# A change to a kernel

A Trainium2 kernel in raw Bass. Each change is traced through the code before it is run; then its result is given, and at the end why.

## The inputs

From the reference program:

~~~python
D_MODEL = 1024
BATCH = 1
SEQ = 512
DEPTH = 1
N_HEADS = 16
N_KV_HEADS = 2
GROUP = N_HEADS // N_KV_HEADS
HEAD_DIM = 64
WINDOW = 128
BLOCK = 128
ATTN_SCALE = 1.0 / math.sqrt(HEAD_DIM)
NEG_INF = -1e30
POOL_WINDOWS = (2, 4, 8, 16)
N_POOL_GROUPS = len(POOL_WINDOWS)
POOL_GROUP = 128
POOL_W = N_POOL_GROUPS * POOL_GROUP
Q_W = N_HEADS * HEAD_DIM
KV_W = N_KV_HEADS * HEAD_DIM
IN_W = Q_W + 2 * KV_W + POOL_W + 2 * D_MODEL
SPLITS = (Q_W, Q_W + KV_W, Q_W + 2 * KV_W, Q_W + 2 * KV_W + POOL_W, Q_W + 2 * KV_W + POOL_W + D_MODEL)
PEER_HEADS = 8
N_KEYS = 128
N_EXPERTS = N_KEYS * N_KEYS
D_KEY = 256
D_HALF = D_KEY // 2
PEER_TOPK = 16
PEER_CHUNK = 128
EPS = 1e-5
MIX_WIDTH = D_MODEL
ATTN_WIDTH = MIX_WIDTH // 2
ATTN_HEADS = ATTN_WIDTH // HEAD_DIM
SGU_WIDTH = MIX_WIDTH - ATTN_WIDTH
SGU_GROUP_DIM = 64
SGU_GROUPS = SGU_WIDTH // SGU_GROUP_DIM
SGU_CHUNK = 128
DILATED_PATTERNS = ((128, 1), (512, 4), (2048, 16))
BLOCK_Q = 128
ROPE_THETA = 500000.0
def setup_inputs(seed=0):
    out = dict(first_inputs(seed))
    for name, value in second_inputs(seed + 1).items():
        if name != "x":
            out[name + "_2"] = value
    return out
def setup_inputs(seed=0):
    import zlib
    import numpy as np
    out = dict(_drawn_inputs(seed))
    spreads = {}
    factors = {'attn_sinks': 5.386, 'sgu_ln_gain_2': 6.123, 'sgu_ln_bias_2': 33.727}
    for name, (base, spread) in spreads.items():
        noise = np.random.default_rng([zlib.crc32(name.encode()), seed]).standard_normal(out[name].shape)
        drawn = base * np.exp(spread * noise) if base else spread * noise
        out[name] = __import__('jax').numpy.asarray(drawn.astype(out[name].dtype))
    for name, factor in factors.items():
        out[name] = (out[name] * factor).astype(out[name].dtype)
    return out
~~~

## The kernel

This version passes the check below. Parts that the changes do not touch are left out, as marked.

~~~python
from contextlib import ExitStack
import numpy as np
import concourse.bass as bass
from concourse import mybir
BF16, F32, F32R, I32, U32 = mybir.dt.bfloat16, mybir.dt.float32, mybir.dt.float32r, mybir.dt.int32, mybir.dt.uint32
ALU, ACT, AX = mybir.AluOpType, mybir.ActivationFunctionType, mybir.AxisListType
P = 128
SEQ, D = 512, 1024
TILES = SEQ // P
CHUNKS = D // P
ITEM = 2048
RAW, SPLIT = 3, 3
HEADS, KV_HEADS, DH = 16, 2, 64
Q_W, KV_W, POOL_W = HEADS * DH, KV_HEADS * DH, 512
WINDOWS = (2, 4, 8, 16)
PAD = 16
EPS1 = 1e-5
SCALE = DH ** -0.5
MASKED = -1e30
PHEADS, KEYS, TOPK = 8, 128, 16
# ... lines 21 to 23 left out
J = 4
# ... lines 25 to 30 left out
HEADS2, W2 = 8, 512
EPS2, LN_EPS = 1e-6, 1e-5
ROT_HALF = 8
FF = 2816
FF_CHUNKS = FF // P
FF_PARTS = (12, 10)
def value_order():
    late, spilled = list(range(EARLY, GROUPS)), list(range(SPILLED))
    order = list(range(SPILLED, EARLY))
    while late or spilled:
        if late:
            order.append(late.pop(0))
        if spilled and len(spilled) >= len(late):
# ... lines 44 to 50 stand in the diff
        ("g_post_ffn", 1024)]
def spans(table):
    at, out = 0, {}
    for name, width in table:
# ... lines 55 to 57 left out
class Engine:
    def __init__(self, sem):
        self.sem, self.count, self.waited, self.steps = sem, 0, {}, []
    def do(self, build, *after, tell=True):
        waits = []
        for sem, value in after:
            if self.waited.get(id(sem), 0) < value:
                self.waited[id(sem)] = value
                waits.append((sem, value))
        self.steps.append((waits, build, tell))
        if tell:
            self.count += 1
            return (self.sem, self.count)
    def start_dma(self, build, sem, total, *after):
        self.do(lambda: build().then_inc(sem, 16), *after, tell=False)
        return (sem, total)
    def run(self, eng):
        for waits, build, tell in self.steps:
# ... lines 76 to 80 left out
class Slot:
    def __init__(self, ap):
        self.ap, self.free = ap, ()
# ... lines 84 to 89 stand in the diff
def build(nc, t, out):
    col, n_col = spans(COLUMNS)
    tab, n_tab = spans(TABLES)
    row, n_row = spans(ROWS)
    with ExitStack() as ctx:
# ... lines 95 to 97 left out
        top = [base]
        def fixed(name, shape, dt=F32):
            size = int(np.prod(shape)) * 4
            tensor = nc.alloc_sbuf_tensor_at(name, [P] + shape, dt, offset=top[0])
            top[0] += -(-size // 32) * 32
            return tensor
        columns = fixed("columns", [n_col])
        tables = fixed("tables", [n_tab])
        v_sink_rows = fixed("v_sink_rows", [144])
# ... lines 107 to 113 stand in the diff
        area_size = nc.sbuf_usable_end - area
        def place(name, at, shape, dt=F32):
            assert at % 32 == 0 and at + int(np.prod(shape)) * 4 <= area_size, (name, area_size)
            return nc.alloc_sbuf_tensor_at(name, [P] + shape, dt, offset=area + at)
        def column(name, c=None):
            s = col[name]
            return columns[:, s] if c is None else columns[:, s.start + c:s.start + c + 1]
        def table(name):
# ... lines 122 to 127 stand in the diff
            return pe.do(lambda: T.matmul(o, l, r, start=start, stop=stop), *after, tell=tell)
        def mm3(o, l, r, start, stop, *after, tell=False):
            mm(o, l[0], r[0], start, False, *after)
            mm(o, l[0], r[1], False, False)
            return mm(o, l[1], r[0], False, stop, tell=tell)
        def turn(o, i, *after, tell=False):
            return pe.do(lambda: T.transpose(o, i, ident), *after, tell=tell)
        def activation(o, i, f, *after, **kw):
            return act.do(lambda: A.activation(o, i, f, **kw), *after)
        def tt_op(eng, builder, o, a, b, op, *after):
            return eng.do(lambda: builder.tensor_tensor(o, a, b, op), *after)
        def vv(o, a, b, op, *after):
            return tt_op(dve, V, o, a, b, op, *after)
        def vs(o, a, s1, op0, *after, s2=None, op1=ALU.bypass):
            return dve.do(lambda: V.tensor_scalar(o, a, s1, s2, op0, op1), *after)
        def stt(o, a, s, b, op0, op1, *after):
            return dve.do(lambda: V.scalar_tensor_tensor(out=o, in0=a, scalar=s, in1=b, op0=op0, op1=op1), *after)
        def split(high, low, x, *after, low_on=None):
            h = activation(high, x, ACT.Copy, *after)
            eng, builder = low_on or (pool, G)
            return h, tt_op(eng, builder, low, x, high.bitcast(F32), ALU.subtract, h, *after)
        small_sem, x_sem = sem("small_loaded"), [sem(f"x_loaded_{n}") for n in range(TILES)]
        for n in range(TILES):
            src = t["x"][n * P:(n + 1) * P, :]
            sp.start_dma(lambda n=n, src=src: S.dma_start(resid[:, n, :], src), x_sem[n], 16)
        smalls = [(columns[:, :], t["columns"]), (tables[:, :], t["tables"]),
                  (v_sink_rows[:, :], t["rows"][0:1, 0:144].to_broadcast([P, 144]))]
        for dst, src in smalls:
            act.start_dma(lambda dst=dst, src=src: A.dma_start(dst, src), small_sem, 0)
        small = (small_sem, 16 * len(smalls))
        x_in = [(x_sem[n], 16) for n in range(TILES)]
        b_v_row, sink_row = v_sink_rows[:, 0:128], v_sink_rows[:, 128:144]
        items = []
# ... lines 161 to 165 left out
        def load_item(n):
# ... lines 167 to 170 left out
            sp.start_dma(lambda: S.dma_start(raw_items[r][:, 0:width], items[n]), raw_sem[r], 0, *raw_free[r])
        def split_item(n):
# ... lines 173 to 176 left out
            there = (raw_sem[r], 16 * (n // RAW + 1))
# ... lines 178 to 209 left out
        for at, g in enumerate(ORDER):
            items += v_items(g)
            if at + AHEAD < GROUPS and ORDER[at + AHEAD] >= EARLY:
                items += u_items(ORDER[at + AHEAD])
# ... lines 214 to 232 stand in the diff
            chunks = [4] * (k_items - 1) + [k_last]
            def products(bank, kk, tile, w, there):
                for c in range(chunks[kk]):
                    first, last = kk == 0 and c == 0, kk == k_items - 1 and c == chunks[kk] - 1
# ... lines 237 to 250 left out
            out_banks = [banks.next() for _ in range(TILES)]
            for kk in range(k_items):
                n, w, there = take()
                dones = [products(out_banks[tile], kk, tile, w, there) for tile in range(TILES)]
# ... lines 255 to 265 stand in the diff
                    if 0 <= step - k < count:
                        stages[k](step - k)
        def rms_stages(src, width, eps, srcs_ready, extra=(), on_scalar=False):
            def square(tile):
# ... lines 270 to 278 left out
                made["var"] = vs(stats[:, 4 + tile:5 + tile], stats[:, tile:tile + 1], 1.0 / width, ALU.mult, a,
                                 s2=eps, op1=ALU.add)
            def root(tile, var):
# ... lines 282 to 290 stand in the diff
            def scale(tile):
                inv = root(tile, var[tile])
                s = normed.next()
                on_way[tile] = s, activation(s.ap[:, 0:width], src(tile), ACT.Copy, inv, *s.free,
# ... lines 295 to 368 stand in the diff
                masked = stt(s.ap[:, 2 * b:2 * b + 2, 0:n],
                             bank.ap.rearrange("p (h k) -> p h k", h=2)[:, :, 0:n], SCALE, mask,
                             ALU.mult, ALU.add, done, *s.free)
# ... lines 372 to 378 stand in the diff
            x = state[u]
            s, st, n = x["s"], x["st"], x["n"]
# ... lines 381 to 385 left out
        def probabilities(u):
            x = state[u]
            s, st, n = x["s"], x["st"], x["n"]
            total, sink_e, inv = (st.ap[:, k, :] for k in (1, 2, 3))
# ... lines 390 to 395 left out
        def turn_probabilities(u):
            x = state[u]
# ... lines 398 to 404 stand in the diff
                x["c"] = activation(pt.ap[:, kb, :], bank.ap, ACT.Copy, done, *pt.free)
                bank.free = (x["c"],)
# ... lines 407 to 474 stand in the diff
            made["ya", c] = activation(ya[:, c, :], bank, ACT.Copy, done, attended)
            return made["ya", c]
        feature_major(ot, 8, ya_finish)
        ot_read = (pe.sem, pe.count)
# ... lines 479 to 493 stand in the diff
            a_items = take()
            halves = {}
            for kind, bias in (("a", "b_ga"), ("p", "b_gp")):
                n, w, there = a_items if kind == "a" else take()
                for e in range(2):
                    c = 2 * pair + e
                    bank = banks.next()
                    for k in range(CHUNKS):
                        done = mm3(bank.ap, tuple(h[:, k * 256 + e * P:k * 256 + (e + 1) * P] for h in w),
                                   tuple(h[:, k, :] for h in xt), k == 0, k == CHUNKS - 1, *there, *bank.free,
                                   tell=(k == CHUNKS - 1))
# ... lines 505 to 509 left out
            n, w, there = take()
            for e in range(2):
                c = 2 * pair + e
                bank = banks.next()
                for k in range(4):
                    done = mm3(bank.ap, tuple(h[:, k * 256 + e * P:k * 256 + (e + 1) * P] for h in w),
                               tuple(h[:, k, :] for h in ypt), k == 0, k == 3, *there, *y_ready, *bank.free,
                               tell=(k == 3))
# ... lines 518 to 525 left out
        x_ready = ga.free
        added = {}
        def residual_add(half):
            def finish(tile, bank, done):
                r = resid[:, tile, half * 512:(half + 1) * 512]
                added[tile] = vv(r, r, bank, ALU.add, done)
                return added[tile]
            return finish
# ... lines 534 to 540 stand in the diff
        sub_keys = place("sub_keys", 24576, [2 * PHEADS, KEYS])
        query = Ring([place(f"query_{n}", 32768 + n * 2048, [SEQ])[:, :] for n in range(2)])
        key_score = Ring([place(f"key_score_{n}", 36864 + n * 2048, [TILES, KEYS])[:, :, :] for n in range(2)])
# ... lines 544 to 576 left out
        def top16(v, i, x, *after):
            a = dve.do(lambda: V.max(v[:, 0:8], x), *after)
            dve.do(lambda: V.max_index(i[:, 0:8], v[:, 0:8], x), a)
            b = dve.do(lambda: V.match_replace(x, v[:, 0:8], x, LOWEST), (dve.sem, dve.count))
# ... lines 581 to 599 left out
        spill = nc.dram_tensor("spilled_hidden", [SPILLED, P, J * SEQ], F32, kind="Internal").ap()
# ... lines 601 to 604 left out
        def hidden_steps(g, j, ring):
# ... lines 606 to 622 left out
            if j == J - 1 and g < SPILLED:
# ... lines 624 to 626 left out
                st = act.start_dma(lambda: A.dma_start(spill[g], src), spill_sem[k], spills[k], a)
# ... lines 628 to 632 left out
        def reload_hidden(g):
# ... lines 634 to 637 left out
            there = act.start_dma(lambda: A.dma_start(dst, spill[g]), reload_sem[k], reloads[k], *slot.free,
# ... lines 639 to 643 left out
        for tile in range(TILES):
            def half(x, which):
                return x[:, tile, :, :].rearrange("p (h two) k -> p two h k", two=2)[:, which, :, :]
            a = vv(cand[:, :, :].rearrange("p h (a b) -> p h a b", a=TOPK),
                   half(top_v, 0).unsqueeze(3).to_broadcast([P, PHEADS, TOPK, TOPK]),
                   half(top_v, 1).unsqueeze(2).to_broadcast([P, PHEADS, TOPK, TOPK]), ALU.add, keys_done,
                   (dve.sem, dve.count))
# ... lines 651 to 660 left out
            for which, at, dst, f in ((0, a_f, first, fa), (1, b_f, second, fb)):
                flat = at.rearrange("p h k -> p (h k)")
                x = vv(same[:, :, :], iota_k, flat.unsqueeze(2).to_broadcast([P, PAIRS, TOPK]), ALU.is_equal, f,
                       as_float, (dve.sem, dve.count))
# ... lines 665 to 675 left out
            for k, src in enumerate((first, second, gate_w)):
                done = turn(bank.ap[:, k * P:(k + 1) * P], src.rearrange("p h k -> p (h k)"), looked, y, *bank.free,
                            tell=(k == 2))
# ... lines 679 to 682 left out
        chosen = (dve.sem, dve.count)
        gates = nc.dram_tensor("expert_gates", [GATE_CHUNKS, KEYS, KEYS, GATE_T], F32, kind="Internal").ap()
        staged = Ring([place(f"staged_{n}", 24576 + n * 16384, [KEYS, GATE_T])[:, :, :] for n in range(2)])
        hot_i, hot_high, hot_low = (
            Ring([place(f"{name}_{n}", 57344 + (at + n) * 2048, [4, KEYS], F32R)[:, :, :] for n in range(depth)])
            for name, at, depth in (("hot_i", 0, 4), ("hot_j_high", 4, 3), ("hot_j_low", 7, 3)))
        stored_sem = [sem(f"gates_stored_{n}") for n in range(2)]
# ... lines 690 to 697 stand in the diff
                return
            tok = 4 * quad
# ... lines 700 to 723 left out
        steps, between = early_steps(), len(early) * CHUNKS
# ... lines 725 to 755 left out
        gates_built = (pe.sem, pe.count)
# ... lines 757 to 763 left out
        def load_gates(at):
# ... lines 765 to 769 left out
            gate_there[g] = (s, act.start_dma(lambda: A.dma_start(s.ap, src), gate_sem[at % 2], 16 * (at // 2 + 1),
# ... lines 771 to 815 left out
        experts_done = (pe.sem, pe.count)
        row_sem = [sem(f"row_loaded_{n}") for n in range(4)]
        def load_row(name, first, last, at, k, *after):
            width = row[last].stop - row[first].start
            dst = place(name, at, [width])
            src = t["rows"][0:1, row[first].start:row[last].stop].to_broadcast([P, width])
            return dst, act.start_dma(lambda: A.dma_start(dst[:, :], src), row_sem[k], 16, *after)
# ... lines 823 to 825 left out
        var = {}
        def final_square(tile):
            square(tile)
            var[tile] = made["var"]
        def final_scale(tile):
# ... lines 831 to 837 stand in the diff
        pos_i = place("pos_i", 65536, [TILES], I32)
        pos_f = place("pos_f", 65568, [TILES])
# ... lines 840 to 850 left out
        masks_in = act.start_dma(lambda: A.dma_start(times_never[:, :], t["dilated_masks"]), masks_sem, 16, *x_ready)
# ... lines 852 to 863 left out
        for part in (part1, part2, part3):
# ... lines 865 to 877 left out
        u_gate = place("u_gate", 24576, [TILES, W2])
# ... lines 879 to 897 left out
        for tile in range(TILES):
# ... lines 899 to 903 left out
            after = (made["qk", 0, tile], made["qk", 1, tile], rope_ready, (dve.sem, dve.count))
# ... lines 905 to 908 left out
        for which, dst in ((0, q2t), (1, k2t)):
# ... lines 910 to 921 left out
        projected = (pe.sem, pe.count)
# ... lines 923 to 925 left out
        o2 = place("o2", 0, [TILES, W2])
# ... lines 927 to 929 left out
        def scores2(u):
            tile, c = units2[u]
            n = (tile + 1) * P
# ... lines 933 to 939 stand in the diff
            state[u] = dict(s=score2.next(), st=stat2.next(), n=n, banks=two)
        def maximum2(u):
# ... lines 942 to 949 left out
        def exponents2(u):
            x = state[u]
            s, n = x["s"], x["n"]
            for par in range(2):
                x["e"] = activation(s.ap[:, par, 0:n], s.ap[:, par, 0:n], ACT.Exp, x["m"],
                                    bias=x["st"].ap[:, 0, par:par + 1])
# ... lines 956 to 964 left out
        def turn_probabilities2(u):
            x = state[u]
# ... lines 967 to 973 stand in the diff
                x["c"] = activation(pt.ap[:, par, 0:n], bank.ap[:, 0:n], ACT.Copy, done, *pt.free)
                bank.free = (x["c"],)
            s.free = (done,)
# ... lines 977 to 983 stand in the diff
                    done = mm(bank.ap[:, par * DH:(par + 1) * DH], x["pt"].ap[:, par, kb * P:(kb + 1) * P],
                              v2[:, kb, head * DH:(head + 1) * DH], kb == 0, kb == tile, x["c"],
# ... lines 986 to 991 left out
            made["o2", tile] = o
# ... lines 993 to 1012 left out
        def gain(tile):
            v = v_gate[:, tile, :]
            b = stt(v, v, stats[:, 8 + tile:9 + tile], ln_rows[:, 0:W2], ALU.mult, ALU.mult, made["deviation"],
# ... lines 1016 to 1022 stand in the diff
            made["gated"] = stt(u, bank.ap[:, 0:256].rearrange("p (n f) -> p n f", n=TILES), column("b_spatial", g), u,
                                ALU.add, ALU.mult, done, *(made[id(u_gate), k] for k in range(TILES)))
            bank.free = (made["gated"],)
        gating = [lambda: centre(0), lambda: centre(1), lambda: centre(2), lambda: centre(3), deviation,
# ... lines 1027 to 1039 stand in the diff
        x_ready = made["normed"]
        y2 = place("y2", 0, [TILES, D])
        turned_all = (pe.sem, pe.count)
        g_pm, g_pm_in = load_row("g_post_mix_row", "g_post_mix", "g_post_mix", 61440, 2, attended2, attended2_d,
                                 turned_all)
        def y_finish(half):
            def finish(tile, bank, done):
# ... lines 1047 to 1051 left out
        out_done = (pe.sem, pe.count)
# ... lines 1053 to 1055 left out
        def add_stages(y, gain, gain_in, srcs_ready):
            square, root = rms_stages(y, D, EPS2, srcs_ready, on_scalar=True)
            var = {}
            def stats_of(tile):
                square(tile)
                var[tile] = made["var"]
            def add(tile):
                added[tile] = add_normed(y(tile), gain, gain_in, tile, root(tile, var[tile]))
# ... lines 1064 to 1070 stand in the diff
        down = place("down", 49152, [TILES, D])
        act_g = Ring([place(f"act_g_{n}", 65536 + n * 2048, [SEQ])[:, :] for n in range(4)])
        normed_done = (*x_ready, (pe.sem, pe.count), (dve.sem, dve.count))
# ... lines 1074 to 1077 left out
        for part, chunks in enumerate(FF_PARTS):
            for pair in range(chunks // 2):
                silu = []
                for kind in range(2):
                    n, w, there = take()
# ... lines 1083 to 1116 left out
            ff_free = ((pe.sem, pe.count),)
            x_ready = keep_x
        out_sem = sem("out_stored")
        down_in = dict(added)
        def store(tile):
            sp.start_dma(lambda: S.dma_start(out[tile * P:(tile + 1) * P, :], resid[:, tile, :]), out_sem, 0,
                         added[tile])
        in_turn(add_stages(lambda n: down[:, n, :], g_pf, g_pf_in, lambda n: (down_in[n],)) + [store])
        sp.do(None, (out_sem, 16 * TILES), *all_stored, *(made["spilled", g] for g in range(SPILLED)), tell=False)
# ... lines 1126 to 1128 left out
        def _(e):
            sp.run(e)
        @block.scalar
        def _(e):
            act.run(e)
        @block.vector
        def _(e):
            dve.run(e)
        @block.gpsimd
        def _(e):
            pool.run(e)
# ... lines 1140 to 1146 stand in the diff
    out = []
    for c in range(c0, c1, 512):
# ... lines 1149 to 1152 left out
def lay_out(i):
    w_in = i["w_in"][0]
    k0, v0 = Q_W, Q_W + KV_W
# ... lines 1156 to 1167 stand in the diff
    items += row_items(i["w_o"][0], 0, D)
    items += column_items(i["w_query"][0], 0, 2048)
# ... lines 1170 to 1172 left out
    gate, up = column_items(i["w_gate_2"][0], 0, FF), column_items(i["w_up_2"][0], 0, FF)
    at = 0
    for chunks in FF_PARTS:
# ... lines 1176 to 1180 left out
    for n, x in enumerate(items):
        weights[n, :, :x.shape[1]] = x
# ... lines 1183 to 1190 stand in the diff
    rows = [b[v0:p0], i["attn_sinks"][0], i["ln_final_g"], i["post_mix_norm_2"][0], i["sgu_ln_gain_2"][0],
            i["sgu_ln_bias_2"][0], i["post_ffn_norm_2"][0]]
# ... lines 1193 to 1212 left out
    count = np.minimum(np.arange(1, PAD + 1)[None, :], np.array(WINDOWS)[:, None]).astype(np.float32)
    freq = np.float32(500000.0) ** (-np.arange(0, 16, 2, dtype=np.float32) / np.float32(16))
    every = lambda r: np.broadcast_to(np.asarray(r, np.float32).reshape(1, -1), (P, np.size(r)))
    parts = [np.eye(P), every(np.arange(P)), every(np.arange(TOPK)), np.where(near, 0.0, MASKED), every(1 / count),
             every(freq)]
    masks = [times, np.where(times > 0, 0.0, MASKED)]
    return tuple(np.ascontiguousarray(np.concatenate(x, axis=1).astype(np.float32)) for x in (parts, masks))
# ... lines 1220 to 1231 left out
~~~

## The check

Each version is built for the chip and then run in the instruction-level simulator with its race detector on. The run must end, and the outputs must be finite and agree with the reference within bounds. A version can fail by a data race, a semaphore race, a deadlock, NaN or inf, wrong values, a read of memory that it has not written, or a refusal by the build. The simulator fills memory that was never written with NaN and refuses most reads of bytes that still belong to an earlier tile.

## Change 1, to the kernel above

~~~diff
--- before.py
+++ after.py
@@ -44,7 +44,7 @@
             order.append(spilled.pop(0))
     return order
 ORDER = value_order()
-COLUMNS = [("b_q", 8), ("b_k", 2), ("b_pool", 4), ("b_ga", 8), ("b_gp", 8), ("g_mix", 8), ("g_ffn", 8),
+COLUMNS = [("b_q", 8), ("b_k", 1), ("b_pool", 4), ("b_ga", 8), ("b_gp", 8), ("g_mix", 8), ("g_ffn", 8),
            ("pool_scale", 4), ("g_pre_mix", 8), ("g_out", 8), ("g_pre_ffn", 8), ("b_spatial", 8)]
 TABLES = [("ident", 128), ("iota", 128), ("iota_k", 16), ("window_mask", 256), ("inv_count", 64), ("inv_freq", 8)]
 ROWS = [("b_v", 128), ("sinks", 16), ("g_final", 1024), ("g_post_mix", 1024), ("ln_gain", 512), ("ln_bias", 512),
@@ -84,6 +84,10 @@
 class Ring:
     def __init__(self, aps):
         self.slots, self.n = [Slot(a) for a in aps], 0
+    def part(self, first, last):
+        ring = Ring([])
+        ring.slots = self.slots[first:last]
+        return ring
     def next(self):
         self.n += 1
         return self.slots[(self.n - 1) % len(self.slots)]
@@ -107,7 +111,10 @@
         neg_sinks = fixed("neg_sinks", [HEADS])
         stats = fixed("stats", [16])
         resid = fixed("resid", [TILES, D])
-        xt = (fixed("xt_high", [CHUNKS, SEQ], F32R), fixed("xt_low", [CHUNKS, SEQ], F32R))
+        xt_low_at = top[0]
+        xt_low, xt_high = fixed("xt_low", [CHUNKS, SEQ], F32R), fixed("xt_high", [CHUNKS, SEQ], F32R)
+        xt = (xt_high, xt_low)
+        xt_gained = nc.alloc_sbuf_tensor_at("xt_gained", [P, CHUNKS, SEQ], F32, offset=xt_low_at)
         raw_items = [fixed(f"raw_{n}", [ITEM]) for n in range(RAW)]
         split_items = [(fixed(f"high_{n}", [ITEM], F32R), fixed(f"low_{n}", [ITEM], F32R)) for n in range(SPLIT)]
         area = top[0]
@@ -122,6 +129,7 @@
             return tables[:, tab[name]]
         ident = table("ident")
         banks = Ring([ctx.enter_context(nc.psum_tensor(f"bank_{n}", [P, 512], F32))[:, :] for n in range(8)])
+        attn_banks, fill_banks = banks.part(0, 6), banks.part(6, 8)
         pe, act, dve, pool, sp = (Engine(sem(n)) for n in ("pe_done", "act_done", "dve_done", "pool_done", "sp_done"))
         V, A, T, G, S = nc.vector, nc.scalar, nc.tensor, nc.gpsimd, nc.sync
         def mm(o, l, r, start, stop, *after, tell=False):
@@ -214,19 +222,25 @@
         for n in range(peer_at, n_w):
             items.append(w_all[n])
         start_stream()
-        def feature_major(x, chunks, finish):
+        def feature_major(*args):
+            for _ in feature_steps(*args, banks):
+                pass
+        def feature_steps(x, chunks, finish, ring):
             for pair in range(chunks // 2):
                 n, w, there = take()
                 k = x_chunks(x)
                 for e in range(2):
-                    bank = banks.next()
+                    bank = ring.next()
                     for c in range(k):
                         done = mm3(bank.ap, tuple(h[:, c * 256 + e * P:c * 256 + (e + 1) * P] for h in w),
                                    tuple(h[:, c, :] for h in x), c == 0, c == k - 1,
                                    *there, *bank.free, *(x_ready if c == 0 else ()), tell=(c == k - 1))
+                        if c < k - 1:
+                            yield
                     if e == 1:
                         give_back(n, done)
                     bank.free = (finish(2 * pair + e, bank.ap, done),)
+                    yield
         def x_chunks(x):
             return x[0].shape[1]
         def token_major(x, k_items, finish, k_last=4, by_tile=False):
@@ -255,11 +269,10 @@
                 give_back(n, dones[-1])
             for tile, bank in enumerate(out_banks):
                 bank.free = (finish(tile, bank.ap, dones[tile]),)
-        NORM_AT = area_size // 32 * 32 - 16384
+        NORM_AT = area_size // 32 * 32 - 12288
         normed = Ring([place(f"normed_{n}", NORM_AT + n * 4096, [D])[:, :] for n in range(2)])
-        squared = Ring([place(f"squared_{n}", NORM_AT + 12288 + n * 2048, [D // 2]).bitcast(BF16)[:, :]
+        squared = Ring([place(f"squared_{n}", NORM_AT + 8192 + n * 2048, [D // 2]).bitcast(BF16)[:, :]
                         for n in range(2)])
-        gained = Ring([place(f"gained_{n}", NORM_AT + 8192 + n * 2048, [4, P])[:, :, :] for n in range(2)])
         def in_turn(stages, count=TILES):
             for step in range(count + len(stages) - 1):
                 for k in reversed(range(len(stages))):
@@ -282,9 +295,9 @@
                 b = activation(stats[:, 4 + tile:5 + tile], stats[:, 4 + tile:5 + tile], ACT.Sqrt, var)
                 return dve.do(lambda: V.reciprocal(stats[:, 8 + tile:9 + tile], stats[:, 4 + tile:5 + tile]), b)
             return square, root
-        def norm_stages(src, width, eps, gain, dst, chunk0, srcs_ready, dst_free=(), extra=()):
+        def norm_stages(src, width, eps, gain, chunk0, srcs_ready, dst_free=(), extra=()):
             square, root = rms_stages(src, width, eps, srcs_ready, extra)
-            var, on_way = {}, {}
+            var, on_way, gained = {}, {}, {}
             def stats_of(tile):
                 square(tile)
                 var[tile] = made["var"]
@@ -295,74 +308,78 @@
                                              scale=stats[:, 8 + tile:9 + tile])
             def turned(tile):
                 s, n = on_way[tile]
+                gained[tile] = []
                 for half in range(width // 512):
                     bank = banks.next()
                     for c in range(4):
                         f = (half * 4 + c) * P
                         done = turn(bank.ap[:, c * P:(c + 1) * P], s.ap[:, f:f + P], n, *bank.free, small,
                                     tell=(c == 3))
-                    g = gained.next()
                     c0 = col[gain].start + chunk0 + half * 4
-                    scaled = vv(g.ap, bank.ap.rearrange("p (c t) -> p c t", c=4),
-                                columns[:, c0:c0 + 4].unsqueeze(2).to_broadcast([P, 4, P]), ALU.mult,
-                                done, *g.free)
-                    bank.free = (scaled,)
                     where = (slice(None), slice(chunk0 + half * 4, chunk0 + half * 4 + 4),
                              slice(tile * P, (tile + 1) * P))
-                    g.free = split(dst[0][where], dst[1][where], g.ap, scaled, *dst_free)
+                    scaled = vv(xt_gained[where], bank.ap.rearrange("p (c t) -> p c t", c=4),
+                                columns[:, c0:c0 + 4].unsqueeze(2).to_broadcast([P, 4, P]), ALU.mult, done, *dst_free)
+                    bank.free = (scaled,)
+                    gained[tile].append((where, scaled))
                 s.free = (done,)
-                made["normed"] = g.free
-            return [stats_of, scale, turned]
+            def halves(tile):
+                for where, scaled in gained[tile]:
+                    made["normed"] = made["normed", tile] = split(xt_high[where], xt_low[where],
+                                                                  xt_gained[where], scaled)
+            return [stats_of, scale, turned, halves]
         made = {}
-        in_turn(norm_stages(lambda n: resid[:, n, :], D, EPS1, "g_mix", xt, 0, lambda n: (x_in[n],)))
+        in_turn(norm_stages(lambda n: resid[:, n, :], D, EPS1, "g_mix", 0, lambda n: (x_in[n],)))
         x_ready = made["normed"]
         ns = vs(neg_sinks[:, :], sink_row, -1.0, ALU.mult, small)
         qt = place("qt", 0, [CHUNKS, SEQ])
         ot = (place("ot_high", 16384, [CHUNKS, SEQ], F32R), place("ot_low", 32768, [CHUNKS, SEQ], F32R))
-        kt = place("kt", 49152, [KV_HEADS, SEQ])
+        kt = place("kt", 49152, [SEQ])
         v_tok = place("v_tok", 53248, [TILES, KV_W])
         score = Ring([place(f"score_{n}", 55296 + n * 4096, [4, 256])[:, :, :] for n in range(3)])
         prob_t = Ring([place(f"prob_t_{n}", 67584 + n * 4096, [2, 512])[:, :, :] for n in range(2)])
         head_stat = Ring([place(f"head_stat_{n}", 75776 + n * 128, [5, 4])[:, :, :] for n in range(4)])
-        o_tmp = Ring([place(f"o_tmp_{n}", 76288 + n * 2048, [4, P])[:, :, :] for n in range(2)])
+        padded = [place(f"padded_{n}", 76288 + n * 2112, [PAD + SEQ]) for n in range(4)]
         def q_finish(c, bank, done):
             made["q", c] = activation(qt[:, c, :], bank, ACT.Identity, done, bias=column("b_q", c))
             return made["q", c]
-        def k_finish(c, bank, done):
-            made["k", c] = activation(kt[:, c, :], bank, ACT.Identity, done, bias=column("b_k", c))
-            return made["k", c]
         feature_major(xt, 8, q_finish)
-        feature_major(xt, 2, k_finish)
         n, w, there = take()
+        bank = banks.next()
+        for c in range(CHUNKS):
+            done = mm3(bank.ap, tuple(h[:, c * P:(c + 1) * P] for h in w), tuple(h[:, c, :] for h in xt), c == 0,
+                       c == CHUNKS - 1, *there, *bank.free, tell=(c == CHUNKS - 1))
+        k_made = activation(kt[:, :], bank.ap, ACT.Identity, done, bias=column("b_k"))
+        bank.free = (k_made,)
         bank = banks.next()
         for tile in range(TILES):
             for c in range(CHUNKS):
                 done = mm3(bank.ap[:, tile * P:(tile + 1) * P], tuple(h[:, c, tile * P:(tile + 1) * P] for h in xt),
-                           tuple(h[:, c * P:(c + 1) * P] for h in w), c == 0, c == CHUNKS - 1, *there, *bank.free,
+                           tuple(h[:, (8 + c) * P:(9 + c) * P] for h in w), c == 0, c == CHUNKS - 1, *bank.free,
                            tell=(c == CHUNKS - 1))
         give_back(n, done)
         v_made = vv(v_tok[:, :, :], bank.ap.rearrange("p (n f) -> p n f", n=TILES),
                     b_v_row.unsqueeze(1).to_broadcast([P, TILES, KV_W]), ALU.add, done)
         bank.free = (v_made,)
-        units = [(blk, g, par) for blk in range(TILES) for g in range(KV_HEADS) for par in range(2)]
+        units = [(blk, g, four) for blk in range(TILES) for g in range(KV_HEADS) for four in range(2)]
         state = {}
         def scores(u):
-            blk, g, par = units[u]
-            rows = slice(par * DH, (par + 1) * DH)
+            blk, g, four = units[u]
+            rows = slice(g * DH, (g + 1) * DH)
             keys = slice(max(blk - 1, 0) * P, (blk + 1) * P)
             n = keys.stop - keys.start
             pair_banks = []
             for b in range(2):
-                bank = banks.next()
+                bank = attn_banks.next()
                 for e in range(2):
-                    c = 4 * g + 2 * b + e
-                    done = mm(bank.ap[:, e * 256:e * 256 + n], qt[rows, c, blk * P:(blk + 1) * P], kt[rows, g, keys],
-                              True, True, *bank.free, made["q", c], made["k", g], tell=(e == 1))
+                    c = 4 * four + 2 * b + e
+                    done = mm(bank.ap[:, e * 256:e * 256 + n], qt[rows, c, blk * P:(blk + 1) * P], kt[rows, keys],
+                              True, True, *bank.free, made["q", c], k_made, tell=(e == 1))
                 pair_banks.append((bank, done))
             state[u] = dict(s=score.next(), st=head_stat.next(), n=n, banks=pair_banks)
         def maximum(u):
             x = state[u]
-            blk, g, par = units[u]
+            blk, g, four = units[u]
             s, st, n = x["s"], x["st"], x["n"]
             mask = table("window_mask")[:, 256 - n:256].unsqueeze(1).to_broadcast([P, 2, n])
             for b, (bank, done) in enumerate(x["banks"]):
@@ -372,7 +389,7 @@
                 bank.free = (masked,)
             neg_max, sink_e = st.ap[:, 0, :], st.ap[:, 2, :]
             m = dve.do(lambda: V.tensor_reduce(neg_max, s.ap[:, :, 0:n], AX.X, ALU.max, negate=True), masked, *st.free)
-            own = slice(8 * g + par, 8 * g + 8, 2)
+            own = slice(8 * g + 4 * four, 8 * g + 4 * four + 4)
             x["m"] = vv(neg_max, neg_max, neg_sinks[:, own], ALU.min, m, ns)
             x["d"] = vv(sink_e, neg_max, sink_row[:, own], ALU.add, x["m"])
         def exponents(u):
@@ -398,7 +415,7 @@
             s, n = x["s"], x["n"]
             pt = x["pt"] = prob_t.next()
             for kb in range(n // P):
-                bank = banks.next()
+                bank = attn_banks.next()
                 for h in range(4):
                     done = turn(bank.ap[:, h * P:(h + 1) * P], s.ap[:, h, kb * P:(kb + 1) * P], x["p"], *bank.free,
                                 tell=(h == 3))
@@ -407,68 +424,73 @@
             s.free = (done,)
         def values(u):
             x = state.pop(u)
-            blk, g, par = units[u]
-            rows = slice(par * DH, (par + 1) * DH)
+            blk, g, four = units[u]
+            rows = slice(g * DH, (g + 1) * DH)
             nb = x["n"] // P
-            bank = banks.next()
+            bank = attn_banks.next()
             for kb in range(nb):
                 done = mm(bank.ap[rows, :], v_tok[:, blk - nb + 1 + kb, g * DH:(g + 1) * DH], x["pt"].ap[:, kb, :],
                           kb == 0, kb == nb - 1, x["c"], v_made, *bank.free, tell=(kb == nb - 1))
             x["pt"].free = (done,)
-            o = o_tmp.next()
-            c = dve.do(lambda: V.tensor_copy(o.ap[rows], bank.ap[rows, :].rearrange("p (c t) -> p c t", c=4)),
-                       done, *o.free)
-            bank.free = (c,)
-            where = (rows, slice(4 * g, 4 * g + 4), slice(blk * P, (blk + 1) * P))
-            o.free = split(ot[0][where], ot[1][where], o.ap[rows], c, low_on=(dve, V))
-            return o.free
-        def attend(count, scores, maximum, exponents, probabilities, turn_probabilities, values, between=None):
+            where = (rows, slice(4 * four, 4 * four + 4), slice(blk * P, (blk + 1) * P))
+            bank.free = split(ot[0][where], ot[1][where], bank.ap[rows, :].rearrange("p (c t) -> p c t", c=4), done,
+                              low_on=(dve, V))
+            return bank.free
+        def attend(count, scores, maximum, exponents, probabilities, turn_probabilities, values, fill, fills,
+                   between=None):
+            parts, filled = 3 * (count + 3), 0
+            def some_fill(part):
+                nonlocal filled
+                while filled < part * fills // parts:
+                    next(fill)
+                    filled += 1
             for s in range(count + 3):
                 if s < count:
                     scores(s)
+                some_fill(3 * s + 1)
                 if 0 <= s - 1 < count:
                     exponents(s - 1)
                 if 0 <= s - 2 < count:
                     probabilities(s - 2)
                     turn_probabilities(s - 2)
+                some_fill(3 * s + 2)
                 if s < count:
                     maximum(s)
                 if s >= 3:
                     last = values(s - 3)
+                some_fill(3 * s + 3)
                 if between:
                     between(s)
             return last
-        o_ready = attend(len(units), scores, maximum, exponents, probabilities, turn_probabilities, values)
+        zeroed = [dve.do(lambda p=p: V.memset(p[:, 0:PAD], 0.0), *x_ready) for p in padded]
+        def padded_finish(g, bank, done):
+            made["padded", g] = activation(padded[g][:, PAD:], bank, ACT.Identity, done, *x_ready,
+                                           bias=column("b_pool", g))
+            return made["padded", g]
+        o_ready = attend(len(units), scores, maximum, exponents, probabilities, turn_probabilities, values,
+                         feature_steps(xt, 4, padded_finish, fill_banks), 4 * CHUNKS)
         attended = (pe.sem, pe.count)
         POOL_AT = 49152
-        padded = Ring([place(f"padded_{n}", POOL_AT + n * 2112, [PAD + SEQ])[:, :] for n in range(2)])
-        sums = [place(f"sums_{n}", POOL_AT + 4224 + n * 2112, [PAD + SEQ]) for n in range(2)]
-        pooled = [place(f"pooled_{n}", POOL_AT + 8448 + n * 2048, [SEQ]) for n in range(4)]
-        w_group = place("w_group", POOL_AT + 16640, [4, P])
-        ypt = (place("ypt_high", POOL_AT + 18688, [4, SEQ], F32R), place("ypt_low", POOL_AT + 26880, [4, SEQ], F32R))
-        y_groups = Ring([place(f"y_group_{n}", POOL_AT + n * 2048, [SEQ])[:, :] for n in range(2)])
+        sums = [place(f"sums_{n}", POOL_AT + n * 2112, [PAD + SEQ]) for n in range(2)]
+        w_group = place("w_group", POOL_AT + 4224, [4, P])
+        ypt = (place("ypt_high", POOL_AT + 6272, [4, SEQ], F32R), place("ypt_low", POOL_AT + 14464, [4, SEQ], F32R))
+        y_groups = Ring([place(f"y_group_{n}", POOL_AT + 22656 + n * 2048, [SEQ])[:, :] for n in range(2)])
         group_sem = sem("group_matrices_loaded")
         w_group_in = act.start_dma(lambda: A.dma_start(w_group[:, :, :], t["w_pool_grp"]), group_sem, 16, attended,
                                    *o_ready)
-        zeroed = [dve.do(lambda s=s: V.memset(s.ap[:, 0:PAD], 0.0), attended, *o_ready) for s in padded.slots]
-        def pool_finish(g, bank, done):
-            p = padded.next()
-            a = activation(p.ap[:, PAD:], bank, ACT.Identity, done, *zeroed, *p.free, bias=column("b_pool", g))
-            src, reach, last = p.ap, 1, a
+        for g in range(4):
+            p, reach, last = padded[g], 1, made["padded", g]
+            src = p
             for k in range(g + 1):
-                dst = sums[k % 2][:, :]
+                dst = sums[k % 2]
                 lo = 2 * reach - 1
-                last = vv(dst[:, lo:], src[:, lo:], src[:, lo - reach:PAD + SEQ - reach], ALU.add, last, *zeroed)
+                last = vv(dst[:, lo:], src[:, lo:], src[:, lo - reach:PAD + SEQ - reach], ALU.add, last, *zeroed,
+                          attended, (dve.sem, dve.count))
                 src, reach = dst, 2 * reach
-            o = pooled[g][:, :]
             inv = table("inv_count").rearrange("p (g k) -> p g k", g=4)[:, g, :]
-            b = stt(o[:, PAD:], src[:, 2 * PAD:], 1.0 / WINDOWS[g], p.ap[:, 2 * PAD:], ALU.mult, ALU.subtract, last)
-            b = vv(o[:, 0:PAD], src[:, PAD:2 * PAD], inv, ALU.mult, b)
-            b = vv(o[:, 0:PAD], o[:, 0:PAD], p.ap[:, PAD:2 * PAD], ALU.subtract, b)
-            p.free = (b,)
-            made["pooled"] = b
-            return a
-        feature_major(xt, 4, pool_finish)
+            b = vv(src[:, PAD:2 * PAD], src[:, PAD:2 * PAD], inv, ALU.mult, last, small)
+            stt(p[:, 2 * PAD:], src[:, 2 * PAD:], 1.0 / WINDOWS[g], p[:, 2 * PAD:], ALU.mult, ALU.subtract, last)
+            made["pooled"] = vv(p[:, PAD:2 * PAD], src[:, PAD:2 * PAD], p[:, PAD:2 * PAD], ALU.subtract, b)
         ya = place("ya", 0, [CHUNKS, SEQ])
         x_ready_norm, x_ready = x_ready, o_ready
         def ya_finish(c, bank, done):
@@ -479,15 +501,15 @@
         x_ready = x_ready_norm
         for g in range(4):
             bank = banks.next()
-            done = mm(bank.ap, w_group[:, g, :], pooled[g][:, :], True, True, made["pooled"], w_group_in, *bank.free,
+            done = mm(bank.ap, w_group[:, g, :], padded[g][:, PAD:], True, True, made["pooled"], w_group_in, *bank.free,
                       tell=True)
             y = y_groups.next()
-            a = vs(y.ap, bank.ap, column("pool_scale", g), ALU.mult, done, *y.free, made["pooled"])
+            a = vs(y.ap, bank.ap, column("pool_scale", g), ALU.mult, done, *y.free)
             bank.free = (a,)
             y.free = split(ypt[0][:, g, :], ypt[1][:, g, :], y.ap, a, low_on=(dve, V))
         y_ready = y.free
         merged = (place("merged_high", 16384, [CHUNKS, SEQ], F32R), place("merged_low", 32768, [CHUNKS, SEQ], F32R))
-        gate = Ring([place(f"gate_{n}", POOL_AT + n * 2048, [SEQ])[:, :] for n in range(4)])
+        gate = Ring([place(f"gate_{n}", 76288 + n * 2048, [SEQ])[:, :] for n in range(4)])
         for s in gate.slots:
             s.free = (*y_ready, done)
         for pair in range(4):
@@ -534,7 +556,7 @@
         for half in range(2):
             token_major(merged, 2, residual_add(half), by_tile=(half == 1))
         mixed_in = (pe.sem, pe.count)
-        in_turn(norm_stages(lambda n: resid[:, n, :], D, EPS1, "g_ffn", xt, 0, lambda n: (added[n],),
+        in_turn(norm_stages(lambda n: resid[:, n, :], D, EPS1, "g_ffn", 0, lambda n: (added[n],),
                             extra=(*y_ready, *x_ready)))
         x_ready = made["normed"]
         hidden = Ring([place(f"hidden_{n}", n * 8192, [J, SEQ])[:, :, :] for n in range(AHEAD)])
@@ -690,8 +712,7 @@
         for s in hot_i.slots + hot_high.slots + hot_low.slots + staged.slots:
             s.free = (chosen, pairs_ready, done)
         quads = SEQ // 4
-        hot_banks, out_banks, hidden_banks = Ring([]), Ring([]), Ring([])
-        hot_banks.slots, out_banks.slots, hidden_banks.slots = banks.slots[0:3], banks.slots[3:6], banks.slots[6:8]
+        hot_banks, out_banks, hidden_banks = banks.part(0, 3), banks.part(3, 6), banks.part(6, 8)
         hot = {}
         def one_hots(quad):
             if quad >= quads:
@@ -831,7 +852,7 @@
             r = resid[:, tile, :]
             added[tile] = stt(r, r, stats[:, 8 + tile:9 + tile], g_final[:, :], ALU.mult, ALU.mult,
                               root(tile, var[tile]), g_final_in)
-        in_turn([final_square, final_scale] + norm_stages(lambda n: resid[:, n, :], D, EPS2, "g_pre_mix", xt, 0,
+        in_turn([final_square, final_scale] + norm_stages(lambda n: resid[:, n, :], D, EPS2, "g_pre_mix", 0,
                                                           lambda n: (added[n],)))
         x_ready = made["normed"]
         scaled_all = added[TILES - 1]
@@ -933,7 +954,7 @@
             two = []
             for par in range(2):
                 rows = slice(par * DH, (par + 1) * DH)
-                bank = banks.next()
+                bank = attn_banks.next()
                 done = mm(bank.ap[:, 0:n], q2t[rows, c, tile * P:(tile + 1) * P], k2t[rows, c, 0:n], True, True,
                           made["t", 0, tile], *(made["t", 1, k] for k in range(tile + 1)), *bank.free, tell=True)
                 two.append((bank, done))
@@ -967,7 +988,7 @@
             s, n = x["s"], x["n"]
             pt = x["pt"] = prob2.next()
             for par in range(2):
-                bank = banks.next()
+                bank = attn_banks.next()
                 for kb in range(n // P):
                     done = turn(bank.ap[:, kb * P:(kb + 1) * P], s.ap[:, par, kb * P:(kb + 1) * P], x["p"],
                                 *bank.free, tell=(kb == n // P - 1))
@@ -977,7 +998,7 @@
         def values2(u):
             x = state.pop(u)
             tile, cc = units2[u]
-            bank = banks.next()
+            bank = attn_banks.next()
             for par in range(2):
                 head = 2 * cc + par
                 for kb in range(tile + 1):
@@ -1016,7 +1037,7 @@
                     ln_rows_in)
             made["v_normed"] = vv(v, v, ln_rows[:, W2:2 * W2], ALU.add, b)
         def mix(g):
-            bank = banks.next()
+            bank = attn_banks.next()
             done = mm(bank.ap[:, 0:256], w_sp[:, g, :], v_gate[:, :, g * DH:(g + 1) * DH], True, True,
                       made["v_normed"], causal, *bank.free, tell=True)
             u = u_gate[:, :, g * DH:(g + 1) * DH]
@@ -1027,13 +1048,13 @@
                   lambda: gain(0), lambda: gain(1), lambda: gain(2), lambda: gain(3),
                   *((lambda g=g: (mix(g), mix(g + 1))) for g in range(0, 8, 2))]
         attend(len(units2), scores2, maximum2, exponents2, probabilities2, turn_probabilities2, values2,
-               between=lambda s: gating[s]() if s < len(gating) else None)
+               iter(()), 0, between=lambda s: gating[s]() if s < len(gating) else None)
         gated = made["gated"]
         attended2 = (pe.sem, pe.count)
         attended2_d = (dve.sem, dve.count)
-        gate_norm = norm_stages(lambda n: u_gate[:, n, :], W2, EPS2, "g_out", xt, 4, lambda n: (gated,),
+        gate_norm = norm_stages(lambda n: u_gate[:, n, :], W2, EPS2, "g_out", 4, lambda n: (gated,),
                                 dst_free=(projected,), extra=(attended2,))
-        attn_norm = norm_stages(lambda n: o2[:, n, :], W2, EPS2, "g_out", xt, 0, lambda n: (made["o2", n],),
+        attn_norm = norm_stages(lambda n: o2[:, n, :], W2, EPS2, "g_out", 0, lambda n: (made["o2", n],),
                                 dst_free=(projected,), extra=(attended2,))
         in_turn([lambda n, f=f, g=g: (f if n < TILES else g)(n % TILES) for f, g in zip(gate_norm, attn_norm)],
                 2 * TILES)
@@ -1064,7 +1085,7 @@
             return [stats_of, add]
         y_in = dict(added)
         in_turn(add_stages(lambda n: y2[:, n, :], g_pm, g_pm_in, lambda n: (y_in[n],))
-                + norm_stages(lambda n: resid[:, n, :], D, EPS2, "g_pre_ffn", xt, 0, lambda n: (added[n],),
+                + norm_stages(lambda n: resid[:, n, :], D, EPS2, "g_pre_ffn", 0, lambda n: (added[n],),
                               dst_free=(out_done,)))
         x_ready = made["normed"]
         ff = (place("ff_high", 0, [FF_PARTS[0], SEQ], F32R), place("ff_low", 24576, [FF_PARTS[0], SEQ], F32R))
@@ -1140,7 +1161,7 @@
         @block.tensor
         def _(e):
             pe.run(e)
-WEIGHTS_BEFORE_PEER = 4 + 1 + 1 + 4 + 2 + 12 + 4 + 8
+WEIGHTS_BEFORE_PEER = 4 + 1 + 4 + 2 + 12 + 4 + 8
 def column_items(w, c0, c1, k=CHUNKS):
     return [w[:, c:c + 256].reshape(k, P, 256).transpose(1, 0, 2).reshape(P, k * 256) for c in range(c0, c1, 256)]
 def row_items(w, c0, c1):
@@ -1156,12 +1177,12 @@
     p0 = v0 + KV_W
     ga0 = p0 + POOL_W
     gp0 = ga0 + D
-    kk = [w_in[:, k0 + g * DH:k0 + (g + 1) * DH] for g in (0, 0, 1, 1)]
-    items = column_items(w_in, 0, Q_W)
-    items += column_items(np.concatenate(kk, axis=1), 0, 256)
-    items.append(w_in[:, v0:v0 + KV_W].reshape(CHUNKS, P, KV_W).transpose(1, 0, 2).reshape(P, -1))
+    q_order = np.arange(Q_W).reshape(KV_HEADS, CHUNKS, DH).transpose(1, 0, 2).reshape(-1)
+    items = column_items(w_in[:, q_order], 0, Q_W)
+    items.append(np.concatenate([w_in[:, c:c + KV_W].reshape(CHUNKS, P, KV_W).transpose(1, 0, 2).reshape(P, -1)
+                                 for c in (k0, v0)], axis=1))
     items += column_items(w_in, p0, ga0)
-    items += column_items(i["w_attn_up"][0], 0, D)
+    items += column_items(i["w_attn_up"][0][q_order], 0, D)
     ga, gp, up = column_items(w_in, ga0, gp0), column_items(w_in, gp0, gp0 + D), column_items(i["w_pool_up"][0], 0, D, 4)
     for c in range(4):
         items += [ga[c], gp[c], up[c]]
@@ -1183,8 +1204,7 @@
     def cols(v):
         return v.reshape(-1, P).T
     b = i["b_in"][0]
-    bk = [b[k0 + g * DH:k0 + (g + 1) * DH] for g in (0, 0, 1, 1)]
-    columns = [cols(b[:Q_W]), cols(np.concatenate(bk)), cols(b[p0:ga0]), cols(b[ga0:gp0]), cols(b[gp0:]),
+    columns = [cols(b[:Q_W][q_order]), cols(b[k0:v0]), cols(b[p0:ga0]), cols(b[ga0:gp0]), cols(b[gp0:]),
                cols(i["ln_mix_g"][0]), cols(i["ln_ffn_g"][0]), cols(i["pool_scale"][0]), cols(i["pre_mix_norm_2"][0]),
                cols(i["attn_out_norm_2"][0]), cols(i["sgu_out_norm_2"][0]), cols(i["pre_ffn_norm_2"][0]),
                i["sgu_b_spatial_2"][0].T]
~~~

### Trace

1. Hunks in order.
 - `b_k` shrinks from 2 columns to 1. `Ring.part` shares Slot objects.
 - `xt_low` is now allocated before `xt_high`, and `xt_gained` (F32) aliases `xt_low`.
 - `attn_banks` is banks 0-5 and `fill_banks` is banks 6-7.
 - `feature_major` now runs `feature_steps`, a generator over a ring.
 - NORM_AT moves to area end minus 12288, and the `gained` ring goes.
 - `norm_stages` writes `xt_gained`, and a fourth stage `halves` splits it.
 - K becomes one [128, 512] tile; K and V weights share one item; q heads are permuted.
 - `padded` is four fixed buffers at 76288; pool products fill attention gaps.
 - Pool sums, `ypt`, `y_groups` and `gate` move.
 - Stage-two attention uses `attn_banks`.
 - The host layout follows: `WEIGHTS_BEFORE_PEER`, `q_order`, columns.

2. Host layout. `q_order` = arange(1024).reshape(2, 8, 64).transpose(1, 0, 2): chunk c holds head c on rows 0-63 and head 8+c on rows 64-127. Scores use `rows = slice(g * DH, ...)` and `c = 4 * four + 2 * b + e`, so the head is 8g + c. `own = slice(8g + 4four, +4)` gives the four heads in order. K columns k0..v0 put kv head g on rows g*64, which matches. `w_attn_up[q_order]` permutes the input rows as `ot` is laid out, and b_q is permuted too. The columns total shrinks by one, as does the concatenation.

3. Item stream. Q has 4 items, KV 1, pool 2, attn_up 4, triples 12, w_o 4, query 8; the constant reads 4+1+4+2+12+4+8. It lists 4 before 2 exactly as the old 4+1+1+4+2 did, one item fewer; the sum 35 holds. The KV item is 2·8·128 = 2048 wide, equal to ITEM. K uses h[:, c*128..], V uses (8+c)*128. The take order is q, KV, pool (fill), attn_up, triples, as the host lists them.

4. `take` inside the generator. `feature_steps` calls `take()` on its first `next`, and after bank e=1 `give_back(n, done)`. Only attention lies between, and it takes no items. Number of yields for chunks=4: per e, 7 inside plus 1 at the end = 8, so 2 pairs × 2 × 8 = 32 = `4 * CHUNKS`. parts = 3·(16+3) = 57; the last call has part 3·18+3 = 57, giving filled = 32. The 32nd `next` runs the last finish and reaches its yield. No StopIteration; all four `made["padded", g]` exist. In stage two `iter(())` with fills 0 never calls next.

5. Do interleaved accumulations break? Fill products of a group go to bank 6 or 7, attention to 0-5, so `first_mm` clearing in one bank leaves the other alone. Slots are shared, so `bank.free` carries on both ways, the finish's activation tick included. Earlier q products used banks 0-7 through `banks`; their `free` is honoured by `*bank.free` at each first use. The Engine skips only waits already covered on that queue.

6. Aliased split. `scaled` writes `xt_gained[where]`, the bytes of `xt_low[where]`. `split` runs ACT Copy from `xt_gained` into `xt_high` after `scaled`, then Pool subtract with out `xt_low`, in0 `xt_gained` at the identical address, in1 `high`, waiting on `h` and `scaled`. Elementwise in place with equal patterns: each element is read before its own write. Dtype F32R and F32 are both 4 bytes. The name is `alloc_sbuf_tensor_at` at a fixed offset, as `place` already overlays tensors.

7. Readers of old `xt`: does the DVE write to `xt_gained` wait for them? Previously `high`, `low` waited on `dst_free`; now `scaled` does, and `split` gets only `scaled`. ACT writing `xt_high` is ordered through `scaled`, which waits on `dst_free`. For the second norm ("g_ffn") `dst_free` is empty, as before; `scaled` waits on a PE transpose `done`, later in PE order than every earlier `xt` matmul, and the Trainium skill states that matmuls complete in program order. For "g_pre_mix" likewise, after the expert phase. The previous Pool write of `xt_low` versus the new DVE write: PE matmuls read after Pool finished, so transitively ordered.

8. Does `made["normed"]` cover all? `halves` for tile 3 sets the last split: h on ACT and the low on Pool. Earlier tiles' splits lie earlier on the same ACT and Pool queues, whose counters are monotonic. In `in_turn` with zip(gate_norm, attn_norm), both lists have four stages, and each keeps its own `gained`. `made["normed"]` ends with attn_norm's tile 3. In the combined lists the added stage only lengthens the loop. A `normed` slot (two) is freed in `turned`, before `scale` of the next pair: with reversed stages at step s, turned(s-2) then scale(s-1), unchanged.

9. NORM_AT area: 8192 for `normed`, then squared 2·2048 = 12288 total, ending at area_size. It starts 4096 later than before, so the space for overlays grows. `padded` ends at 76288+8448 = 84736; the old pool end was POOL_AT+35072 = 84224, and `o_tmp` ended at 80384. Area size: usable 208 KiB less the fixed part is at least 196608+ in the old layout? Fixed: resid 16384, xt 32768, raw 24576, split 49152 sum to 122880, plus columns, tables and small ones near 4 KiB, so the area is about 86 KB, and NORM_AT about 74 KB. Thus `padded`, from 76288, lies over `normed` and `squared`, as `o_tmp` did before.

10. Is that overlap ordered in the first phase? `zeroed` memsets wait on `*x_ready`, and `padded_finish` on `*x_ready`: the last splits. PE transposes reading `normed` precede `scaled`, which precedes the split; the DVE squares precede `scaled` on the DVE queue. Space: 84736 must fit. Tables total 600 columns (2400 B), columns 77 (308→320), v_sink_rows 576, neg_sinks 64, stats 64, giving about 3424. 212992 − 122880 − 3424 = 86688 before unprinted lines 95-97 `base`, which are not shown. `gate` ends 76288+8192 = 84480, below 84736. The old end was 84224, so growth is 512 B; the later `act_g` placement of the passing code reaches 65536+8192 only. Margin about 1.9 KB less an unseen base.

11. After attention: `sums` at 49152-53376 overlays `kt` (2048) and v_tok (53248-55296); vv waits on `attended`. `w_group` at 53376 overlays v_tok, waits on `attended` and `o_ready`. `ypt` 55424-71808 overlays `score` and `prob_t`: written by split after a PE product waiting on `made["pooled"]`. `prob_t` readers are PE values before `attended`; `score` users are DVE/ACT/PE earlier. `y_groups` 71808-75904 overlays prob_t's second slot and `head_stat` from 75776. `head_stat` is read by ACT in `exponents` and by DVE in `maximum` and `probabilities`, all ahead of the turn transposes, hence before `attended`.

12. Pool arithmetic: g=0 needs one addition; `sums` start at column `lo`; the reads begin at PAD or 2·PAD, above 2·8−1 = 15. The next group's write of sums[0] waits `(dve.sem, dve.count)`, all earlier DVE. The unreturned `stt` writes `p[:, 32:]` in place, while the final `vv` touches 16:32; `made["pooled"]` has a later count on the same DVE semaphore, but is completion of `stt` covered? The Trainium skill calls the ScalarE/VectorE queues strict FIFO. `inv` multiply and `stt` touch disjoint columns, and `b` orders the last `vv`.

13. Values now split straight from PSUM: ACT reads the bank, then DVE subtract reads the bank and `high` after `h`, so the two engines never share it at once. Only one PSUM input per instruction. Operands start at 0 or 64 together. `bank.free` holds both ticks. `*o_ready` is the last pair, later than all earlier ones per queue.

14. `gate` overlays `padded` at 76288. `s.free = (*y_ready, done)`: `done` is the last group product that reads `padded`, and DVE readers precede `y_ready`. The next `normed` use ("g_ffn") overlaps `gate`; its `extra` has `y_ready` and `x_ready = ga.free`. Scores' PE operands at rows 64-127 come from qt and kt together, and the different row tiles by g fall on different banks: the bank ring gives g changes new banks, each waiting on its readers.

15. Forecast: no fault stands. The riskiest access is `xt_gained` written over `xt_low`, closed by `done, *dst_free` on `scaled`; remaining doubt lies in the unseen base and in the space near 84736.

Verdict before the run: it passes the check (chance of passing: 77 in 100).

### Result

The version passed the check.

## Why change 1 passed

A near version failed with a data race:

~~~text
RaceCondition: Single-core race (core 0)
WRITE(gate_3_102) without proper synchronization with prior op READ(ypt_high_92) which is PE instruction #949, but this WRITE is only synchronized with PE instructions through #936.
Prior Instruction I-11525 :  PE Matmult out=[dt.float32@bank_3_set:[[512, 128], [1, 512]]] in=[dt.float32r@ypt_high_92_set:[[2048, 128], [1, 512]], dt.float32r@high_1_63_set+128:[[2048, 128], [1, 128]]] start_tensor_calc=True stop_tensor_calc=False tile_size=(128, 128) tile_position=(0, 0) 
[cut]
~~~

From that version to this one:

~~~diff
--- before.py
+++ after.py
@@ -510,5 +510,5 @@
         y_ready = y.free
         merged = (place("merged_high", 16384, [CHUNKS, SEQ], F32R), place("merged_low", 32768, [CHUNKS, SEQ], F32R))
-        gate = Ring([place(f"gate_{n}", POOL_AT + n * 2048, [SEQ])[:, :] for n in range(4)])
+        gate = Ring([place(f"gate_{n}", 76288 + n * 2048, [SEQ])[:, :] for n in range(4)])
         for s in gate.slots:
             s.free = (*y_ready, done)
~~~

The place most likely to break is the `gate` ring, because the change moves `ypt` down beside it. `ypt_high` is now at `POOL_AT + 6272` = 55424 and `ypt_low` ends at 71808; `y_groups` ends at 75904.

The line that keeps it right is `place(f"gate_{n}", 76288 + n * 2048, [SEQ])`. The ring then takes 76288 to 84480, above all of them and over `padded`. `s.free = (*y_ready, done)` covers that overlay: `done` is the last group product reading `padded`.

The near version left `gate` at `POOL_AT + n * 2048`. Its `gate_3` takes 55296 to 57344, sharing 1920 bytes with `ypt_high`. The message names WRITE(gate_3_102) against READ(ypt_high_92) by PE instruction #949, with PE waits only through #936. The `s.free` wait precedes the pool-up products that read `ypt`, so it cannot cover them; #949 opens the `e` = 1 pool-up bank (`+128`, `start_tensor_calc=True`) and the `e` = 0 bank takes twelve matmuls, #937 to #948, so #936 is the last gate product before them, and the racing write is likely the fill of `gate_3` from that product, whose lines are left out.

In the kernel before the change the same `gate` line was safe because `ypt_high` began at `POOL_AT + 18688` = 67840, beyond the ring's end at 57344. The deciding rule, from the message, is that a write must be synchronized with the earlier PE read of its bytes. A chip run: not run.

The trace in hindsight. Step 14 decided it, with step 11's ranges: `gate` over `padded`, closed by `(*y_ready, done)`. It never asked whether `gate` clears `ypt`, and step 15 ranked `xt_gained` riskiest instead.

Step 9 is false: "at least 196608+"; 212992 − 122880 leaves 90112 before the small tensors. Its "as `o_tmp` did before" is false for `squared`: the old `squared` began 4096 bytes below the area's end, above `o_tmp`'s end at 80384, and `o_tmp` lay over `normed` and `gained`. Step 10 is false: "columns 77 (308→320)"; the table sums to 81, so 324→352. "about 3424" is then 3456, and "86688" is 86656; 84736 still leaves 1920 before the unseen base.

The pass settles the space doubt, since `place` asserts its bound. Steps 10 (`base`), 11 (`head_stat` readers) and 14 (`ga.free`) leaned on left-out lines.

To carry over. When a layout change moves one buffer toward a ring whose placement is unchanged, recompute both byte ranges, and check that the waits of each write into the ring, its initial `free` waits included, cover every reader of the data it now overwrites.
